# A change to a kernel

A Trainium2 kernel in Tile for eight cores. Each change is traced through the code before it is run; then its result is given, and at the end why.

## The inputs

From the reference program:

~~~python
D_MODEL = 1024
BATCH = 1
SEQ = 256
DEPTH = 2
HEAD_DIM = 64
N_HEADS_SB = 8
N_HEADS_RET = 8
N_HEADS_SWA = 16
N_KV_SWA = 4
WINDOW = 128
Q_BLOCK = 128
RET_CHUNK = 128
ROPE_THETA = 10000.0
N_GROUPS = 4
EXPERTS_PER_GROUP = 8
N_EXPERTS = N_GROUPS * EXPERTS_PER_GROUP
TOP_K_IN_GROUP = 2
D_EXPERT = 512
MOE_BLOCK = 256
EPS = 1e-6
W_SB = N_HEADS_SB * HEAD_DIM
W_RET = N_HEADS_RET * HEAD_DIM
IN_AB = 3 * W_SB + 4 * W_RET
OUT_AB = W_SB + W_RET
W_Q_SWA = N_HEADS_SWA * HEAD_DIM
W_KV_SWA = N_KV_SWA * HEAD_DIM
IN_C = W_Q_SWA + 2 * W_KV_SWA
N_EVEN = (DEPTH + 1) // 2
N_ODD = DEPTH // 2
kernel_name = 'hybrid_sb_retnet_swa_hmoe'
_drawn_inputs = setup_float32
def setup_float32(seed: int = 0) -> dict:
    key = jax.random.key(0)
    ks = jax.random.split(key, 20)
    f32 = jnp.float32
    nrm = lambda k, shape, fan_in: jax.random.normal(k, shape, f32) * (fan_in ** -0.5)
    return {
        'x': jax.random.normal(ks[0], (BATCH, SEQ, D_MODEL), f32),
        'attn_norm_g': 1.0 + 0.02 * jax.random.normal(ks[1], (DEPTH, D_MODEL), f32),
        'ffn_norm_g': 1.0 + 0.02 * jax.random.normal(ks[2], (DEPTH, D_MODEL), f32),
        'w_in_ab': nrm(ks[3], (N_EVEN, D_MODEL, IN_AB), D_MODEL),
        'w_out_ab': nrm(ks[4], (N_EVEN, OUT_AB, D_MODEL), OUT_AB),
        'ret_gn_g': 1.0 + 0.02 * jax.random.normal(ks[5], (N_EVEN, W_RET), f32),
        'w_in_c': nrm(ks[6], (N_ODD, D_MODEL, IN_C), D_MODEL),
        'b_in_c': 0.02 * jax.random.normal(ks[7], (N_ODD, IN_C), f32),
        'sinks': 0.5 * jax.random.normal(ks[8], (N_ODD, N_HEADS_SWA), f32),
        'w_out_c': nrm(ks[9], (N_ODD, W_Q_SWA, D_MODEL), W_Q_SWA),
        'b_out_c': 0.02 * jax.random.normal(ks[10], (N_ODD, D_MODEL), f32),
        'w_group': nrm(ks[11], (DEPTH, D_MODEL, N_GROUPS), D_MODEL),
        'w_expert_router': nrm(ks[12], (DEPTH, D_MODEL, N_EXPERTS), D_MODEL),
        'w_gate': nrm(ks[13], (DEPTH, N_EXPERTS, D_MODEL, D_EXPERT), D_MODEL),
        'w_up': nrm(ks[14], (DEPTH, N_EXPERTS, D_MODEL, D_EXPERT), D_MODEL),
        'w_down': nrm(ks[15], (DEPTH, N_EXPERTS, D_EXPERT, D_MODEL), D_EXPERT),
        'final_norm_g': 1.0 + 0.02 * jax.random.normal(ks[16], (D_MODEL,), f32),
    }
def setup_float32(seed=0):
    import zlib
    import numpy as np
    out = dict(_drawn_inputs(seed))
    spreads = {}
    factors = {'sinks': 4.896, 'final_norm_g': 2.864}
    for name, (base, spread) in spreads.items():
        noise = np.random.default_rng([zlib.crc32(name.encode()), seed]).standard_normal(out[name].shape)
        drawn = base * np.exp(spread * noise) if base else spread * noise
        out[name] = __import__('jax').numpy.asarray(drawn.astype(out[name].dtype))
    for name, factor in factors.items():
        out[name] = (out[name] * factor).astype(out[name].dtype)
    return out
def setup_inputs():
    return {k: jnp.asarray(v).astype(jnp.bfloat16) for k, v in setup_float32(0).items()}
~~~

## The kernel

This version passes the check below.

~~~python
import numpy as np
import ml_dtypes
from concourse import mybir
import concourse.bass as bass
AL = ("core_a", "core_b", "hbm")
BF = mybir.dt.bfloat16
F32 = mybir.dt.float32
F16 = mybir.dt.float16
AF = mybir.ActivationFunctionType
OP = mybir.AluOpType
AX = mybir.AxisListType
ALL = [list(range(8))]
NEG = -1.0e30
EPS = 1e-6
NBUF = 28
FLIGHT = 3
EXTRA_ENGINES = (mybir.EngineType.PE, mybir.EngineType.Activation, mybir.EngineType.DVE, mybir.EngineType.Pool,
                 mybir.EngineType.SP)
def input_shard_spec():
    return {
        "w_gate": (None, AL, None, None),
        "w_up": (None, AL, None, None),
        "w_down": (None, AL, None, None),
        "w_out_c": (None, AL, None),
    }
def _tables():
    P = 128
    i = np.arange(P)
    ident = np.eye(P)
    negu = np.where(i[:, None] >= i[None, :], -1.0, 0.0)
    lstrict = np.where(i[:, None] < i[None, :], 1.0, 0.0)
    perm = np.zeros((P, P))
    for o in range(P):
        b, r = divmod(o, 64)
        if r < 32:
            perm[b * 64 + r + 32, o] = -1.0
        else:
            perm[b * 64 + r - 32, o] = 1.0
    iota1 = np.broadcast_to(np.arange(1, 33)[None, :], (P, 32))
    strict = np.where(i[:, None] < i[None, :], 0.0, NEG)
    zero = np.zeros((P, P))
    sbmask = np.concatenate([strict, zero, strict], 1)
    causal = np.where(i[None, :] <= i[:, None], 0.0, NEG)
    prev = np.where(i[None, :] > i[:, None], 0.0, NEG)
    swmask = np.concatenate([causal, prev, causal], 1)
    pos = np.arange(256, dtype=np.float64)
    inv = 10000.0 ** (-np.arange(0, 64, 2, dtype=np.float64) / 64)
    ang = pos[:, None] * inv[None, :]
    cos = np.tile(np.cos(ang).T, (4, 1))
    sin = np.tile(np.sin(ang).T, (4, 1))
    blk = np.zeros((P, P))
    blk[64:, 64:] = 1.0 / 64
    tokid = i // 32 % 2 * 16 + i % 16
    same = (tokid[:, None] == tokid[None, :]) * 1.0
    tsel = (tokid[:, None] == np.arange(32)[None, :]) * 1.0
    e4 = np.zeros((P, P))
    for j in range(4):
        e4[j] = (i // 64 * 2 + i // 16 % 2 == j) * 1.0
    parts = [("ident", ident), ("negu", negu), ("lstrict", lstrict), ("perm", perm),
             ("iota1", iota1), ("sbmask", sbmask), ("swmask", swmask), ("blk", blk), ("same", same), ("tsel", tsel), ("e4", e4)]
    offs, o = {}, 0
    for n, a in parts:
        offs[n] = (o, a.shape[1])
        o += a.shape[1]
    tab = np.concatenate([a for _, a in parts], 1).astype(ml_dtypes.bfloat16)
    tab16 = np.concatenate([ident, cos, sin], 1).astype(np.float16)
    dec = np.zeros((8, P, 384))
    for h in range(8):
        lg = np.log(1.0 - 2.0 ** (-5.0 - h))
        q = np.arange(256)
        d0 = q[None, :] - i[:, None]
        dd = np.where(d0 >= 0, np.exp(lg * np.maximum(d0, 0)), 0.0)
        dec[h] = np.concatenate([dd, dd[:, :128]], 1)
    return tab, offs, dec.reshape(8 * P, 384).astype(np.float16), tab16
def kernel(tc, ins, outs):
    nc = tc.nc
    tab_np, offs, dec_np, t16_np = _tables()
    t16_d = nc.inline_tensor(t16_np, name="ctab16")
    tab_d = nc.inline_tensor(tab_np, name="ctab")
    dec_d = nc.inline_tensor(dec_np, name="cdec")
    sync_dep = mybir.DependencyInfo(mybir.DependencyClass.Sync, mybir.DependencyReason.DATA)
    V, S, G, T = nc.vector, nc.scalar, nc.gpsimd, nc.tensor
    with tc.sbuf_pool(name="cst", bufs=1) as cst, tc.sbuf_pool(name="wk", bufs=1) as wk_, \
         tc.sbuf_pool(name="ring", bufs=NBUF) as ring, tc.psum_pool(name="ps", bufs=8) as psp:
        def bank(shape, dt=F32):
            return psp.tile(shape, dt, name="bank", tag="bank")
        def after(a_, b_):
            tc.add_manual_dep(a_.ins, b_.ins.name, sync_dep, reason="order on the engine")
        class WK:
            def tile(self, shape, dt, name, tag=None, **kw):
                n = int(np.prod(shape[1:])) * (4 if dt == F32 else 2)
                if tag is not None:
                    return wk_.tile(shape, dt, name=name, tag=tag)
                if n <= 256:
                    return wk_.tile(shape, dt, name=name)
                if n <= 1024:
                    return wk_.tile(shape, dt, name=name, tag="t1", bufs=12)
                if n <= 2048:
                    return wk_.tile(shape, dt, name=name, tag="t2", bufs=7)
                return wk_.tile(shape, dt, name=name, tag="t4", bufs=2)
        wk = WK()
        pid = nc.sync.partition_id()
        pida = nc.scalar.partition_id()
        pidg = nc.gpsimd.partition_id()
        tab = cst.tile([128, tab_np.shape[1]], BF, name="tab")
        S.preload_act_table_set("natural_log_exp_and_others")
        nc.scalar.dma_start(out=tab[:, 0:128], in_=tab_d[:, 0:128])
        ra = cst.tile([8, 128], BF, name="ra")
        nc.scalar.dma_start(out=ra[:], in_=ins["attn_norm_g"][0].rearrange("(k p) -> k p", p=128))
        gnb = cst.tile([128, 1], BF, name="gnb")
        nc.scalar.dma_start(out=gnb[64:128, :], in_=ins["ret_gn_g"][0, bass.ds(pida * 64, 64)].rearrange("(p o) -> p o", o=1))
        x_sb = ring.tile([128, 2, 1024], BF, name="x_sb", tag="wp")
        xv = ins["x"][0].rearrange("(n p) d -> p n d", p=128)
        nc.sync.dma_start(out=x_sb[:, 0], in_=xv[:, 0])
        nc.scalar.dma_start(out=x_sb[:, 1], in_=xv[:, 1])
        win = [ring.tile([128, 8, 4 - i, 64], BF, name=f"win{i}", tag="wp") for i in range(2)]
        wv = ins["w_in_ab"][0].rearrange("(k p) (s h e) -> p k s h e", p=128, s=7, h=8)
        for s_, slot in ((0, 0), (3, 1), (1, 2), (4, 3), (2, 4), (5, 5), (6, 6)):
            nc.sync.dma_start(out=win[slot // 4][:, :, slot % 4].unsqueeze(2), in_=wv[:, :, s_, bass.ds(pid, 1), :])
        nc.sync.dma_start(out=tab[:, 128:], in_=tab_d[:, 128:])
        t16 = cst.tile([128, 640], F16, name="t16")
        nc.sync.dma_start(out=t16[:], in_=t16_d[:, :])
        id16, cosv, sinv = t16[:, 0:128], t16[:, 128:384], t16[:, 384:640]
        dec = cst.tile([128, 384], F16, name="dec")
        nc.sync.dma_start(out=dec[:], in_=dec_d[bass.ds(pid * 128, 128), :])
        wo = cst.tile([128, 1024], BF, name="wo")
        nc.sync.dma_start(out=wo[0:64, :], in_=ins["w_out_ab"][0, bass.ds(pid * 64, 64), :])
        nc.sync.dma_start(out=wo[64:128, :], in_=ins["w_out_ab"][0, bass.ds(pid * 64 + 512, 64), :])
        def C(n):
            o, w = offs[n]
            return tab[:, o:o + w]
        ident = C("ident")
        rows = cst.tile([64, 128], BF, name="rows")
        V.memset(rows[:], 0.0)
        G.dma_start(out=rows[16:32, :], in_=ins["ffn_norm_g"][:, :].rearrange("l (k p) -> (l k) p", p=128))
        xo = cst.tile([128, 256], BF, name="xo")
        for hf in range(2):
            for n in range(2):
                for j in range(2):
                    o_, c_ = 64 * hf + 32 * n + 16 * j, 512 * hf + 256 * j
                    G.dma_start(out=xo[o_:o_ + 16, :], in_=ins["x"][0, bass.ds(pidg * 16 + 128 * n, 16), c_:c_ + 256])
        rq = cst.tile([4, 5, 256], BF, name="rq")
        for v, src in enumerate((ins["ffn_norm_g"][0], ins["attn_norm_g"][1], ins["ffn_norm_g"][1], ins["final_norm_g"][:], ins["b_out_c"][0])):
            G.dma_start(out=rq[:, v], in_=src.rearrange("(j c) -> j c", j=4))
        G.dma_start(out=rows[48:49, :], in_=ins["b_in_c"][:, bass.ds(pidg * 128, 128)])
        kvg = pidg // 2
        G.dma_start(out=rows[49:50, 0:64], in_=ins["b_in_c"][:, bass.ds(kvg * 64 + 1024, 64)])
        G.dma_start(out=rows[49:50, 64:128], in_=ins["b_in_c"][:, bass.ds(kvg * 64 + 1024, 64)])
        bv = cst.tile([1, 64], BF, name="bv")
        G.dma_start(out=bv[:], in_=ins["b_in_c"][:, bass.ds(kvg * 64 + 1280, 64)])
        sinkb = cst.tile([128, 2], BF, name="sinkb")
        G.dma_start(out=sinkb[:], in_=ins["sinks"][0, bass.ds(pidg * 2, 2)].partition_broadcast(128))
        wrb = cst.tile([128, 2, 8, 36], BF, name="wrb")
        epsb = cst.tile([128, 1], F32, name="epsb")
        V.memset(epsb[:], EPS)
        onesb = cst.tile([128, 128], BF, name="onesb")
        V.memset(onesb[:], 1.0)
        ones32 = cst.tile([128, 128], F32, name="ones32")
        V.memset(ones32[:], 1.0)
        negones = cst.tile([128, 128], BF, name="negones")
        V.memset(negones[:], -1.0)
        def rsqrt(out, in_, scale, tmp):
            S.activation(tmp, in_, AF.Ln, bias=epsb[0:in_.shape[0]] if in_.shape[0] < 128 else epsb[:], scale=scale)
            S.activation(out, tmp, AF.Exp, scale=-0.5)
        wpieces = {}
        stream = []
        def queued(d, gate=None):
            if len(stream) >= FLIGHT:
                tc.add_manual_dep(d.ins, stream[-FLIGHT].ins.name, sync_dep, reason="limit weight DMAs in flight")
            if gate is not None:
                after(d, gate)
            stream.append(d)
        def load_piece(l, mat, a, b, gate=None, es=(0, 4)):
            if (l, mat, a, b) not in wpieces:
                wpieces[(l, mat, a, b)] = ring.tile([128, 4, 512], BF, name="wp", tag="wp")
            t = wpieces[(l, mat, a, b)]
            es = slice(*es)
            if mat == "d":
                src = ins["w_down"][l].rearrange("e (k p) (h f) -> p k h e f", p=128, h=2)[:, a, b]
            else:
                src = ins["w_gate" if mat == "g" else "w_up"][l].rearrange("e (k p) f -> p k e f", p=128)[:, a]
            queued(nc.sync.dma_start(out=t[:, es], in_=src[:, es]), gate)
        hT = ring.tile([128, 8, 256], F16, name="hT", tag="wp")
        wqc = cst.tile([128, 8, 128], BF, name="wqc")
        wkc = cst.tile([128, 8, 2, 64], BF, name="wkc")
        wvc = cst.tile([128, 8, 64], BF, name="wvc")
        woc = cst.tile([128, 1024], BF, name="woc")
        kv = pid // 2
        wgn = cst.tile([8, 2, 512], BF, name="wgn")
        def load_router():
            nc.sync.dma_start(out=wgn[:], in_=ins["w_group"].rearrange("l (k p) g -> k l (p g)", k=8))
            for l in range(2):
                nc.sync.dma_start(out=wrb[:, l, :, 4:36], in_=ins["w_expert_router"][l].rearrange("(k p) g -> p k g", p=128))
        wcv = ins["w_in_c"][0].rearrange("(k p) c -> p k c", p=128)
        def load_cq():
            queued(nc.sync.dma_start(out=wqc[:], in_=wcv[:, :, bass.ds(pid * 128, 128)]))
        def load_ckv():
            queued(nc.sync.dma_start(out=wkc[:, :, 0, :], in_=wcv[:, :, bass.ds(kv * 64 + 1024, 64)]))
            queued(nc.sync.dma_start(out=wvc[:], in_=wcv[:, :, bass.ds(kv * 64 + 1280, 64)]))
        def load_woc():
            queued(nc.sync.dma_start(out=woc[:], in_=ins["w_out_c"][0]))
        plan = []
        for l in range(2):
            for m_ in "gu":
                plan += [(l, m_, k, 0) for k in range(8)]
            plan += [(l, "d", fc, h_) for h_ in range(2) for fc in range(4)]
        def loads(n, gate=None):
            for _ in range(n):
                if plan:
                    p_ = plan.pop(0)
                    load_piece(*p_, gate=gate, es=(2, 4) if p_ in wpieces else (0, 4))
        loads(4)
        load_router()
        loads(7)
        pva = bank([128, 8], BF)
        T.transpose(pva[:], ra[:], ident[0:8, 0:8])
        gac = cst.tile([128, 8], F32, name="gac")
        V.tensor_copy(gac[:], pva[:])
        ss = wk.tile([128, 2], F32, name="ss")
        junk = wk.tile([128, 1024], BF, name="junk", tag="rcv")
        rs = wk.tile([128, 2], F32, name="rs")
        ms = wk.tile([128, 2], F32, name="ms")
        gat = gac[:].unsqueeze(2)
        for n in range(2):
            pt = bank([128, 8, 128], BF)
            for k in range(8):
                T.transpose(pt[:, k], x_sb[:, n, k * 128:(k + 1) * 128], ident)
            V.tensor_tensor(hT[:, 0:5, n * 128:(n + 1) * 128], pt[:, 0:5], gat[:, 0:5].to_broadcast([128, 5, 128]), op=OP.mult)
            for k in range(5, 8):
                S.activation(hT[:, k, n * 128:(n + 1) * 128], pt[:, k], AF.Copy, scale=gac[:, k:k + 1])
        for n in range(2):
            S.activation(junk[:], x_sb[:, n], AF.Square, accum_out=ss[:, n:n + 1])
        rsqrt(rs[:], ss[:], 1.0 / 1024, ms[:])
        dg = wk.tile([128, 2, 128], F32, name="dg")
        for n in range(2):
            V.tensor_scalar_mul(dg[:, n], ident, rs[:, n:n + 1])
        prb = bank([128, 256])
        T.matmul(prb[:], lhsT=ones32[:], rhs=dg[:].rearrange("p n c -> p (n c)"), start=True, stop=True)
        rb = wk.tile([128, 256], F32, name="rb")
        S.activation(rb[:], prb[:], AF.Copy)
        pqk = bank([128, 2, 256])
        for gi in range(2):
            for k in range(8):
                T.matmul(pqk[:, gi], lhsT=win[0][:, k, 2 * gi:2 * gi + 2], rhs=hT[:, k], start=(k == 0), stop=(k == 7))
        qkb = wk.tile([128, 2, 256], F16, name="qkb")
        V.scalar_tensor_tensor(qkb[:, 0], pqk[:, 0], 0.125, rb[:], op0=OP.mult, op1=OP.mult)
        V.tensor_tensor(qkb[:, 1], pqk[:, 1], rb[:], op=OP.mult)
        qs = qkb[0:64, 0]
        pvv = bank([128, 2, 2, 64])
        for n in range(2):
            for k in range(8):
                T.matmul(pvv[:, n], lhsT=hT[:, k, n * 128:(n + 1) * 128], rhs=win[1][:, k, 0:2], start=(k == 0), stop=(k == 7))
        pg = bank([128, 256])
        for k in range(8):
            last_mm = T.matmul(pg[64:128, :], lhsT=win[1][:, k, 2, :], rhs=hT[:, k], start=(k == 0), stop=(k == 7))
        gnf = cst.tile([128, 1], F32, name="gnf")
        G.tensor_copy(gnf[64:128, :], gnb[64:128, :])
        pz = bank([128, 384])
        T.matmul(pz[:], lhsT=ident, rhs=C("sbmask"), start=True, stop=False)
        T.matmul(pz[:, 0:256], lhsT=qkb[0:64, 1, 0:128], rhs=qs, start=False, stop=False)
        T.matmul(pz[:, 256:384], lhsT=qkb[0:64, 1, 128:256], rhs=qs[:, 128:256], start=False, stop=True)
        zc = wk.tile([128, 384], F32, name="zc")
        V.tensor_scalar_min(zc[:], pz[:], 40.0)
        ze = wk.tile([128, 384], F32, name="ze")
        S.activation(ze[:], zc[:], AF.Exp)
        zl = wk.tile([128, 384], F32, name="zl")
        S.activation(zl[:], ze[:], AF.Ln, bias=1.0)
        sp = wk.tile([128, 384], F16, name="sp")
        V.tensor_tensor(sp[:], zl[:], pz[:], op=OP.max)
        T.matmul(pz[:, 0:256], lhsT=C("negu"), rhs=sp[:, 0:256], start=False, stop=False, skip_group_check=True)
        T.matmul(pz[:, 128:256], lhsT=negones[:], rhs=sp[:, 256:384], start=False, stop=False, skip_group_check=True)
        T.matmul(pz[:, 256:384], lhsT=C("negu"), rhs=sp[:, 256:384], start=False, stop=True, skip_group_check=True)
        wz = wk.tile([128, 384], F16, name="wz")
        S.activation(wz[:], pz[:], AF.Exp)
        va = wk.tile([128, 2, 64], F16, name="va")
        vr = wk.tile([128, 2, 64], F16, name="vr")
        vmean = wk.tile([128, 2], F32, name="vmean")
        V.tensor_reduce(vmean[:], pvv[:, :, 1, :], axis=AX.X, op=OP.add)
        vms = wk.tile([128, 2], F32, name="vms")
        V.tensor_scalar_mul(vms[:], vmean[:], 1.0 / 64)
        for n in range(2):
            S.activation(va[:, n], pvv[:, n, 0, :], AF.Copy, scale=rs[:, n:n + 1])
            V.tensor_scalar(vr[:, n], pvv[:, n, 1, :], vms[:, n:n + 1], rs[:, n:n + 1], op0=OP.subtract, op1=OP.mult)
        prot = bank([128, 2, 256])
        T.matmul(prot[64:128], lhsT=C("perm")[64:128, 64:128], rhs=qkb[64:128], start=True, stop=True)
        t1 = wk.tile([128, 2, 256], F16, name="t1")
        V.tensor_tensor(t1[64:128], qkb[64:128], cosv[64:128].unsqueeze(1).to_broadcast([64, 2, 256]), op=OP.mult)
        t2 = wk.tile([128, 2, 256], F16, name="t2")
        V.tensor_tensor(t2[64:128], prot[64:128], sinv[64:128].unsqueeze(1).to_broadcast([64, 2, 256]), op=OP.mult)
        qkr = wk.tile([128, 2, 256], F16, name="qkr")
        V.tensor_tensor(qkr[64:128], t1[64:128], t2[64:128], op=OP.add)
        pi = bank([128, 384])
        T.matmul(pi[:, 0:256], lhsT=qkr[64:128, 1, 0:128], rhs=qkr[64:128, 0], start=True, stop=True)
        T.matmul(pi[:, 256:384], lhsT=qkr[64:128, 1, 128:256], rhs=qkr[64:128, 0, 128:256], start=True, stop=True)
        ar = wk.tile([128, 384], F16, name="ar")
        V.tensor_tensor(ar[:], pi[:], dec[:], op=OP.mult)
        po = bank([128, 256])
        T.matmul(po[64:128, :], lhsT=vr[:, 0], rhs=ar[:, 0:256], start=True, stop=False)
        T.matmul(po[64:128, 128:256], lhsT=vr[:, 1], rhs=ar[:, 256:384], start=False, stop=True)
        poa = bank([128, 256])
        T.matmul(poa[0:64, :], lhsT=va[:, 0], rhs=wz[:, 0:256], start=True, stop=False)
        last_pv = T.matmul(poa[0:64, 128:256], lhsT=va[:, 1], rhs=wz[:, 256:384], start=False, stop=True)
        gg = wk.tile([128, 256], F32, name="gg")
        V.tensor_tensor(gg[64:128], pg[64:128], rb[64:128], op=OP.mult)
        gc = wk.tile([128, 256], F32, name="gc")
        V.tensor_scalar_max(gc[64:128], gg[64:128], -40.0)
        ge = wk.tile([128, 256], F32, name="ge")
        S.activation(ge[64:128], gc[64:128], AF.Exp, scale=-1.0)
        gl = wk.tile([128, 256], F32, name="gl")
        S.activation(gl[64:128], ge[64:128], AF.Ln, bias=1.0)
        gr_ = wk.tile([128, 256], F32, name="gr_")
        S.activation(gr_[64:128], gl[64:128], AF.Exp, scale=-1.0)
        gs = wk.tile([128, 256], F32, name="gs")
        V.scalar_tensor_tensor(gs[64:128], gg[64:128], gnf[64:128, :], gr_[64:128], op0=OP.mult, op1=OP.mult)
        sq = wk.tile([128, 256], BF, name="sq")
        S.activation(sq[64:128], po[64:128], AF.Square)
        pvr = bank([128, 256])
        T.matmul(pvr[64:128], lhsT=C("blk")[64:128, 64:128], rhs=sq[64:128], start=True, stop=True)
        vv = wk.tile([128, 256], F32, name="vv")
        rv = wk.tile([128, 256], F32, name="rv")
        S.activation(vv[64:128], pvr[64:128], AF.Ln, bias=epsb[64:128])
        S.activation(rv[64:128], vv[64:128], AF.Exp, scale=-0.5)
        gs2 = wk.tile([128, 256], F32, name="gs2")
        V.tensor_tensor(gs2[64:128], gs[64:128], rv[64:128], op=OP.mult)
        cat = wk.tile([128, 256], F16, name="cat")
        V.tensor_tensor(cat[64:128], po[64:128], gs2[64:128], op=OP.mult)
        S.activation(cat[0:64], poa[0:64], AF.Copy)
        pv = bank([128, 64], BF)
        tp_ = T.transpose(pv[:], rows[:], ident[0:64, 0:64])
        after(tp_, last_pv)
        cols = cst.tile([128, 64], F32, name="cols")
        V.tensor_copy(cols[:], pv[:])
        prq = [bank([128, 2, 256]) for _ in range(3)]
        gq = cst.tile([128, 5, 256], BF, name="gq")
        for v in range(5):
            T.matmul(prq[v // 2][:, v % 2], lhsT=C("e4")[0:4, :], rhs=rq[:, v], start=True, stop=True)
        for v in range(3):
            S.activation(gq[:, 2 * v:min(2 * v + 2, 5)], prq[v][:, 0:(2 if v < 2 else 1)], AF.Copy)
        h_own = cst.tile([128, 256], F32, name="h_own0")
        G.tensor_copy(h_own[:], xo[:])
        same32 = cst.tile([128, 128], F32, name="same32")
        G.tensor_scalar_mul(same32[:], C("same"), 1.0 / 1024)
        tsel32 = cst.tile([128, 32], F32, name="tsel32")
        G.tensor_copy(tsel32[:], C("tsel"))
        id32 = cst.tile([128, 128], F32, name="id32")
        G.tensor_copy(id32[:], ident)
        pwg = bank([128, 2, 4, 8], BF)
        for l in range(2):
            wgv = wgn[:, l].rearrange("k (p g) -> k g p", g=4)
            for g_ in range(4):
                after(T.transpose(pwg[:, l, g_], wgv[:, g_], ident[0:8, 0:8]), last_pv)
        V.tensor_copy(wrb[:, :, :, 0:4], pwg[:].rearrange("p l g k -> p l k g"))
        wrg = cst.tile([128, 2, 8, 36], F32, name="wrg")
        for l in range(2):
            G.tensor_tensor(wrg[:, l], wrb[:, l], cols[:, 16 + 8 * l:24 + 8 * l].unsqueeze(2).to_broadcast([128, 8, 36]), op=OP.mult)
        def feed(where, gate):
            if where == "ao0":
                loads(3, gate)
                load_ckv()
            elif where == "mask0":
                loads(10, gate)
                load_cq()
                load_woc()
            elif where == "moe0":
                loads(3, gate)
                load_piece(*plan[0], gate=gate, es=(0, 2))
            elif where == "at1":
                loads(10, gate)
            elif where == "ao1":
                loads(3, gate)
                load_piece(*plan[0], gate=gate, es=(0, 2))
            elif where == "mask1":
                loads(24, gate)
        def reduce_scatter(part_fn, name, res):
            rcv = wk.tile([128, 8, 256], F16, name="rcv_" + name, tag="rcv")
            snds = []
            for hf in range(2):
                snd = wk.tile([128, 2, 512], F16, name=f"snd{hf}_" + name, tag=f"snd{hf}")
                mm, bs, add = part_fn(hf)
                if add is None:
                    V.tensor_copy(snd[:, 0], bs[0][:])
                else:
                    V.tensor_tensor(snd[:, 0], bs[0][:], add, op=OP.add)
                ev = S.activation(snd[:, 1], bs[1][:], AF.Copy)
                snds.append(snd)
            feed(name, ev)
            acc = bank([128, 256])
            after(T.matmul(acc[:], lhsT=id32[:], rhs=res[:], start=True, stop=False, skip_group_check=True), mm)
            with tc.collective(replica_groups=ALL, shared_outs=[rcv[:]], sems=2) as cc:
                incs = [cc.remote_dma_broadcast_einops(rcv[64 * hf:64 * hf + 64], snds[hf][:], remote_sem=cc.sems[hf],
                                                       rearrange="R (S q) n (j c) -> S (n j q) R c", sizes={"q": 16, "j": 2})
                        for hf in range(2)]
                for hf in range(2):
                    cc.wait_inc(cc.sems[hf], incs[hf], acquire=[rcv[64 * hf:64 * hf + 64]])
            for hf in range(2):
                hs_ = slice(64 * hf, 64 * hf + 64)
                for R in range(8):
                    T.matmul(acc[hs_], lhsT=id16[hs_, hs_], rhs=rcv[hs_, R], start=False, stop=(R == 7), skip_group_check=True)
            return acc
        def attn_out(w, name, res):
            def fo(hf):
                bs = [bank([128, 512]) for _ in range(2)]
                for n in range(2):
                    mm = T.matmul(bs[n][:], lhsT=cat[:, n * 128:(n + 1) * 128], rhs=w[:, hf * 512:(hf + 1) * 512], start=True, stop=True)
                return mm, bs, None
            return reduce_scatter(fo, name, res)
        def norm_q(h, v, name, dt=F16):
            jk = wk.tile([128, 256], BF, name="jk_" + name)
            sq_ = wk.tile([128, 1], F32, name="sq_" + name)
            S.activation(jk[:], h[:], AF.Square, accum_out=sq_[:])
            pss = bank([128, 1])
            T.matmul(pss[:], lhsT=same32[:], rhs=sq_[:], start=True, stop=True)
            rstd = wk.tile([128, 1], F32, name="rstd_" + name)
            vs = wk.tile([128, 1], F32, name="vs_" + name)
            rsqrt(rstd[:], pss[:], 1.0, vs[:])
            xn = wk.tile([128, 256], dt, name="xn_" + name)
            V.scalar_tensor_tensor(xn[:], h[:], rstd[:], gq[:, v], op0=OP.mult, op1=OP.mult)
            return xn, sq_
        GATHER = "R (h n j q) c -> S (R q) h n j c"
        ones_f = cst.tile([128, 1], F16, name="ones_f")
        G.memset(ones_f[:], 1.0)
        def extra_round(l, f, pos, gt, ext):
            V.tensor_scalar_add(pos[:], pos[:], -32.0)
            sel = wk.tile([128, 2, 4, 32], F16, name=f"xsel{l}", tag="xsel")
            V.tensor_tensor(sel[:], pos[:].unsqueeze(3).to_broadcast([128, 2, 4, 32]),
                            C("iota1").unsqueeze(1).unsqueeze(1).to_broadcast([128, 2, 4, 32]), op=OP.is_equal)
            xg = wk.tile([128, 8, 128], F16, name=f"xxg{l}", tag="xg")
            for half in range(2):
                b = bank([128, 4, 128])
                for kk in range(4):
                    k = half * 4 + kk
                    for n in range(2):
                        T.matmul(b[:, kk], lhsT=f[:, k // 4, n, k // 2 % 2, k % 2 * 128:k % 2 * 128 + 128], rhs=sel[:, n],
                                 start=(n == 0), stop=(n == 1))
                V.tensor_copy(xg[:, 4 * half:4 * half + 4], b[:])
            gu = []
            for m_ in "gu":
                b = bank([128, 512])
                for k in range(8):
                    for j in range(4):
                        T.matmul(b[32 * j:32 * j + 32], lhsT=xg[:, k, 32 * j:32 * j + 32], rhs=wpieces[(l, m_, k, 0)][:, j],
                                 start=(k == 0), stop=(k == 7), tile_position=(0, 32 * j))
                gu.append(b)
            hs = wk.tile([128, 512], F16, name=f"xhs{l}", tag="xhs")
            S.activation(hs[:], gu[0][:], AF.Silu)
            hh = wk.tile([128, 512], F16, name=f"xhh{l}", tag="xhh")
            V.tensor_tensor(hh[:], hs[:], gu[1][:], op=OP.mult)
            pht = bank([128, 4, 128], F16)
            for c in range(4):
                T.transpose(pht[:, c], hh[:, c * 128:(c + 1) * 128], id16)
            hTt = wk.tile([128, 4, 128], F16, name=f"xhT{l}", tag="xhT")
            V.tensor_copy(hTt[:], pht[:])
            sw = wk.tile([128, 2, 4, 32], F16, name=f"xsw{l}", tag="xsw")
            V.tensor_tensor(sw[:], sel[:], gt[:].unsqueeze(3).to_broadcast([128, 2, 4, 32]), op=OP.mult)
            pst = bank([128, 2, 128], F16)
            for n in range(2):
                T.transpose(pst[:, n], sw[:, n], id16)
            swT = wk.tile([128, 256], F16, name=f"xswT{l}", tag="xswT")
            V.tensor_copy(swT[:], pst[:].rearrange("c n q -> c (n q)"))
            for half in range(2):
                py = bank([128, 512])
                for fc in range(4):
                    for j in range(4):
                        T.matmul(py[32 * j:32 * j + 32], lhsT=hTt[:, fc, 32 * j:32 * j + 32],
                                 rhs=wpieces[(l, "d", fc, half)][:, j], start=(fc == 0), stop=(fc == 3), tile_position=(0, 32 * j))
                ysb = wk.tile([128, 512], F16, name=f"xys{l}{half}", tag="xhh")
                V.tensor_copy(ysb[:], py[:])
                for n in range(2):
                    b = bank([128, 512])
                    T.matmul(b[:], lhsT=swT[:, n * 128:(n + 1) * 128], rhs=ysb[:], start=True, stop=True)
                    ex = ext[:, n, half * 512:(half + 1) * 512]
                    V.tensor_tensor(ex, b[:], ex, op=OP.add)
        def moe(l, h, h_sb):
            ext = wk.tile([128, 2, 1024], F16, name=f"ext{l}", tag="ext")
            z_ = G.memset(ext[:], 0.0)
            if l == 1:
                after(z_, at1_ev)
            def t(shape, nm, dt=F32):
                return wk.tile(shape, dt, name=f"{nm}{l}")
            pht_ = bank([128, 2, 128])
            for i in range(2):
                T.transpose(pht_[:, i], h_sb[:, i * 128:(i + 1) * 128], id32[:])
            hr_T = t([128, 2, 2, 2, 32], "hrT")
            for i in range(2):
                V.tensor_copy(hr_T[:, i].rearrange("p h j (n q) -> p h j n q", n=2),
                              pht_[:, i].rearrange("p (h n j q) -> p h j n q", h=2, n=2, j=2))
            pl = bank([32, 64])
            for m in range(8):
                T.matmul(pl[:, 0:36], lhsT=hr_T[:, m % 2, m // 4, m // 2 % 2], rhs=wrg[:, l, m], start=(m == 0), stop=(m == 7))
            xn, sqs = norm_q(h, 2 * l, f"moe{l}")
            f = wk.tile([128, 2, 2, 2, 256], F16, name=f"f{l}", tag="f")
            mk = wk.tile([128, 2, 4], F16, name=f"mk{l}")
            gt = wk.tile([128, 2, 4], F32, name=f"gt{l}")
            gm = wk.tile([32, 32], F32, name=f"gm{l}")
            prt = bank([32, 1])
            T.matmul(prt[:], lhsT=tsel32[:], rhs=sqs[:], start=True, stop=True)
            rtok_ = t([32, 2], "rtok")
            rsqrt(rtok_[:, 0:1], prt[:], 1.0 / 1024, rtok_[:, 1:2])
            rtok = rtok_[:, 0:1]
            L = t([32, 36], "L")
            V.tensor_copy(L[:], pl[:, 0:36])
            gmax = t([32, 1], "gmax")
            V.tensor_reduce(gmax[:], L[:, 0:4], axis=AX.X, op=OP.max)
            ohb = t([32, 4], "ohb")
            V.tensor_scalar(ohb[:], L[:, 0:4], gmax[:], NEG, op0=OP.is_lt, op1=OP.mult)
            lem = t([32, 32], "lem")
            V.tensor_tensor(lem[:].rearrange("t (g e) -> t g e", g=4), L[:, 4:36].rearrange("t (g e) -> t g e", g=4),
                            ohb[:].unsqueeze(2).to_broadcast([32, 4, 8]), op=OP.add)
            m8 = t([32, 8], "m8")
            feed(f"mask{l}", V.max(m8[:], lem[:]))
            mown = t([32, 32], "mown", F16)
            V.tensor_scalar(mown[:], lem[:], m8[:, 1:2], None, op0=OP.is_ge)
            nb = t([32, 2], "nb")
            V.scalar_tensor_tensor(nb[:, 0:1], gmax[:], -1.0, rtok, op0=OP.mult, op1=OP.mult)
            V.scalar_tensor_tensor(nb[:, 1:2], m8[:, 0:1], -1.0, rtok, op0=OP.mult, op1=OP.mult)
            ge_ = t([32, 4], "ge")
            gsum = t([32, 1], "gsum")
            S.activation(ge_[:], L[:, 0:4], AF.Exp, bias=nb[:, 0:1], scale=rtok, accum_out=gsum[:])
            ee = t([32, 32], "ee")
            S.activation(ee[:], lem[:], AF.Exp, bias=nb[:, 1:2], scale=rtok)
            em = t([32, 32], "em")
            es = t([32, 1], "es")
            V.scalar_tensor_tensor(em[:], lem[:], m8[:, 1:2], ee[:], op0=OP.is_ge, op1=OP.mult, accum_out=es[:])
            den = t([32, 1], "den")
            V.tensor_tensor(den[:], es[:], gsum[:], op=OP.mult)
            rec = t([32, 1], "rec")
            V.reciprocal(rec[:], den[:])
            V.tensor_scalar_mul(gm[:], em[:], rec[:])
            with tc.collective(replica_groups=ALL, shared_outs=[f[:], mk[:], gt[:]], sems=3) as cc:
                r0, r1, r2 = cc.sems
                i0 = cc.remote_dma_broadcast_einops(f[:], xn[:], remote_sem=r0, repeat=GATHER, sizes={"q": 16, "j": 2, "h": 2})
                i1 = cc.remote_dma_broadcast_einops(mk[:], mown[:], remote_sem=r1, rearrange="R (n q) (S e) -> S (R q) n e",
                                                    sizes={"q": 16, "e": 4})
                i2 = cc.remote_dma_broadcast_einops(gt[:], gm[:], remote_sem=r2, rearrange="R (n q) (S e) -> S (R q) n e",
                                                    sizes={"q": 16, "e": 4})
                cc.wait_inc(r1, i1, acquire=[mk[:]])
                cc.wait_inc(r0, i0, acquire=[f[:]])
                cc.wait_inc(r2, i2, acquire=[gt[:]])
            msk = mk
            pp = bank([128, 2, 4])
            T.matmul(pp[:], lhsT=C("lstrict"), rhs=msk[:], start=True, stop=False)
            T.matmul(pp[:, 1], lhsT=onesb[:], rhs=msk[:, 0], start=False, stop=True)
            pos = t([128, 2, 4], "pos")
            V.scalar_tensor_tensor(pos[:], pp[:], 1.0, msk[:], op0=OP.add, op1=OP.mult)
            sel = t([128, 2, 4, 32], "sel", F16)
            V.tensor_tensor(sel[:], pos[:].unsqueeze(3).to_broadcast([128, 2, 4, 32]),
                            C("iota1").unsqueeze(1).unsqueeze(1).to_broadcast([128, 2, 4, 32]), op=OP.is_equal)
            pc = bank([1, 4])
            for n in range(2):
                T.matmul(pc[:], lhsT=ones_f[:, 0:1], rhs=msk[:, n], start=(n == 0), stop=(n == 1))
            cm = t([1, 2], "cm")
            V.tensor_reduce(cm[:, 0:1], pc[:], axis=AX.X, op=OP.max)
            V.tensor_scalar(cm[:, 1:2], cm[:, 0:1], 1.0 / 32, -1.0 / 32 - 0.484375, op0=OP.mult, op1=OP.add)
            V.tensor_scalar_max(cm[:, 1:2], cm[:, 1:2], 0.0)
            nri = wk.tile([1, 1], mybir.dt.int32, name=f"nri{l}")
            V.tensor_copy(nri[:], cm[:, 1:2])
            nr = nc.values_load(nri[0:1, 0:1], engines=EXTRA_ENGINES, min_val=0, max_val=7)
            with tc.If(nr > 0):
                with tc.For_i(0, nr, 1):
                    extra_round(l, f, pos, gt, ext)
            xg = wk.tile([128, 8, 128], F16, name=f"xg{l}", tag="xg")
            for half in range(2):
                b = bank([128, 4, 128])
                for kk in range(4):
                    k = half * 4 + kk
                    for n in range(2):
                        T.matmul(b[:, kk], lhsT=f[:, k // 4, n, k // 2 % 2, k % 2 * 128:k % 2 * 128 + 128], rhs=sel[:, n], start=(n == 0), stop=(n == 1))
                if half == 0:
                    xg_ev = V.tensor_copy(xg[:, 0:4], b[:])
                else:
                    S.activation(xg[:, 4:8], b[:], AF.Copy)
            hgp = bank([128, 512])
            for k in range(8):
                for j in range(4):
                    T.matmul(hgp[32 * j:32 * j + 32], lhsT=xg[:, k, 32 * j:32 * j + 32], rhs=wpieces[(l, "g", k, 0)][:, j],
                             start=(k == 0), stop=(k == 7), tile_position=(0, 32 * j))
            hup = bank([128, 512])
            for k in range(8):
                for j in range(4):
                    up_last = T.matmul(hup[32 * j:32 * j + 32], lhsT=xg[:, k, 32 * j:32 * j + 32], rhs=wpieces[(l, "u", k, 0)][:, j],
                             start=(k == 0), stop=(k == 7), tile_position=(0, 32 * j))
            sw = t([128, 2, 4, 32], "sw", F16)
            after(V.tensor_tensor(sw[:], sel[:], gt[:].unsqueeze(3).to_broadcast([128, 2, 4, 32]), op=OP.mult), xg_ev)
            pst = bank([128, 2, 128], F16)
            for n in range(2):
                after(T.transpose(pst[:, n], sw[:, n], id16), up_last)
            swT = t([128, 256], "swT", F16)
            V.tensor_copy(swT[:], pst[:].rearrange("c n q -> c (n q)"))
            hs = t([128, 512], "hs")
            si = S.activation(hs[:], hgp[:], AF.Silu)
            after(S.preload_act_table_set("natural_log_exp_and_others"), si)
            hh = t([128, 512], "hh", F16)
            V.tensor_tensor(hh[:], hs[:], hup[:], op=OP.mult)
            hTt = t([128, 4, 128], "hTt", F16)
            for c2 in range(2):
                pht = bank([128, 2, 128], F16)
                for c in range(2):
                    T.transpose(pht[:, c], hh[:, (2 * c2 + c) * 128:(2 * c2 + c + 1) * 128], id16)
                if c2 == 0:
                    V.tensor_copy(hTt[:, 0:2], pht[:])
                else:
                    S.activation(hTt[:, 2:4], pht[:], AF.Copy)
            ysb = t([128, 2, 512], "ysb", F16)
            bs4 = [[bank([128, 512]) for _ in range(2)] for _ in range(2)]
            for half in range(2):
                T.matmul(bs4[half][1][:], lhsT=id16, rhs=ext[:, 1, half * 512:(half + 1) * 512], start=True, stop=False)
            def down(half, fcs, py):
                for fc in fcs:
                    for c2 in range(2):
                        for j in range(4):
                            mm = T.matmul(py[c2][32 * j:32 * j + 32], lhsT=hTt[:, fc, 32 * j:32 * j + 32],
                                          rhs=wpieces[(l, "d", fc, half)][:, j, 256 * c2:256 * c2 + 256],
                                          start=(fc == 0), stop=(fc == 3), tile_position=(0, 32 * j))
                            if half == 1 and fc == 3 and c2 == 0 and j == 0:
                                after(mm, comb0)
                return mm
            def ysb_out(half, py):
                V.tensor_copy(ysb[:, half, 0:256], py[0][:])
                S.activation(ysb[:, half, 256:512], py[1][:], AF.Copy)
            def combine(half):
                for n in range(2):
                    mm = T.matmul(bs4[half][n][:], lhsT=swT[:, n * 128:(n + 1) * 128], rhs=ysb[:, half], start=(n == 0), stop=True)
                    if half == 0 and n == 0:
                        after(mm, down_a)
                return mm
            py0 = [bank([128, 256]) for _ in range(2)]
            down(0, range(4), py0)
            ysb_out(0, py0)
            py1 = [bank([128, 256]) for _ in range(2)]
            down_a = down(1, range(3), py1)
            comb0 = combine(0)
            down(1, [3], py1)
            def fcomb(half):
                if half == 1:
                    ysb_out(1, py1)
                    mm = combine(1)
                else:
                    mm = comb0
                return mm, bs4[half], ext[:, 0, half * 512:(half + 1) * 512]
            return reduce_scatter(fcomb, f"moe{l}", h_sb)
        acc = attn_out(wo, "ao0", h_own)
        h1 = cst.tile([128, 256], F32, name="h1")
        V.tensor_copy(h1[:], acc[:])
        acc = moe(0, acc, h1)
        h2 = cst.tile([128, 256], F32, name="h2")
        h2_add = V.tensor_copy(h2[:], acc[:])
        h2b = cst.tile([128, 256], F32, name="h2b")
        G.tensor_tensor(h2b[:], h2[:], gq[:, 4], op=OP.add)
        after(V.tensor_copy(wkc[:, :, 1, :], wkc[:, :, 0, :]), h2_add)
        xn, _ = norm_q(acc, 1, "at1")
        pxt = bank([128, 2, 128], F16)
        for i in range(2):
            T.transpose(pxt[:, i], xn[:, i * 128:(i + 1) * 128], id16)
        xnT = wk.tile([128, 4, 2, 32], F16, name="xnT")
        for n in range(2):
            ev = V.tensor_copy(xnT[:].rearrange("p (h j) i (q n) -> p n h j i q", n=2, h=2)[:, n],
                          pxt[:].rearrange("p i (h n j q) -> p n h j i q", h=2, n=2, j=2)[:, n])
        feed("at1", ev)
        at1_ev = ev
        hT = wk.tile([128, 8, 8, 32], F16, name="hT1")
        with tc.collective(replica_groups=ALL, shared_outs=[hT[:]], sems=1) as cc:
            (r,) = cc.sems
            inc = cc.remote_dma_broadcast_einops(hT[:], xnT[:].rearrange("p k i t -> p (k i) t"), remote_sem=r,
                                                 repeat="R p m t -> S p m R t")
            cc.wait_inc(r, inc, acquire=[hT[:]])
        hTv = hT[:].rearrange("p m r (q n) -> p m n (r q)", n=2)
        pqk = bank([128, 2, 256])
        for k in range(8):
            T.matmul(pqk[:, 0], lhsT=wqc[:, k], rhs=hTv[:, k], start=(k == 0), stop=(k == 7))
        for k in range(8):
            T.matmul(pqk[:, 1], lhsT=wkc[:, k], rhs=hTv[:, k], start=(k == 0), stop=(k == 7))
        pvv = bank([128, 2, 64])
        for n in range(2):
            for k in range(8):
                T.matmul(pvv[:, n], lhsT=hTv[:, k, n], rhs=wvc[:, k], start=(k == 0), stop=False)
            T.matmul(pvv[:, n], lhsT=onesb[:][0:1, :], rhs=bv[:], start=False, stop=True)
        qkb = wk.tile([128, 2, 256], F16, name="qkb1")
        S.activation(qkb[:, 0], pqk[:, 0], AF.Identity, bias=cols[:, 48:49])
        V.tensor_scalar_add(qkb[:, 1], pqk[:, 1], cols[:, 49:50])
        vc = wk.tile([128, 2, 64], F16, name="vc")
        S.activation(vc[:], pvv[:], AF.Copy)
        prot = bank([128, 2, 256])
        T.matmul(prot[:], lhsT=C("perm"), rhs=qkb[:], start=True, stop=True)
        t1 = wk.tile([128, 2, 256], F16, name="t1c")
        V.tensor_tensor(t1[:], qkb[:], cosv.unsqueeze(1).to_broadcast([128, 2, 256]), op=OP.mult)
        t2 = wk.tile([128, 2, 256], F16, name="t2c")
        V.tensor_tensor(t2[:], prot[:], sinv.unsqueeze(1).to_broadcast([128, 2, 256]), op=OP.mult)
        qkr = wk.tile([128, 2, 256], F16, name="qkrc")
        V.tensor_tensor(qkr[:], t1[:], t2[:], op=OP.add)
        sinkf = wk.tile([128, 2], F32, name="sinkf")
        G.tensor_copy(sinkf[:], sinkb[:])
        nsk = wk.tile([128, 2], F32, name="nsk")
        G.tensor_scalar_mul(nsk[:], sinkf[:], -1.0)
        cat = wk.tile([128, 256], F16, name="catc")
        po = bank([128, 256])
        pT = wk.tile([128, 6, 128], F16, name="pT")
        sls = (slice(0, 128), slice(128, 384))
        ps, mx, nneg, esk, psm, dn, rdn, pex, pno = ([None] * 2 for _ in range(9))
        for h in range(2):
            hp = slice(64 * h, 64 * h + 64)
            ps[h] = bank([128, 384])
            T.matmul(ps[h][:], lhsT=ident, rhs=C("swmask"), start=True, stop=False)
            T.matmul(ps[h][:, 0:128], lhsT=qkr[hp, 0, 0:128], rhs=qkr[hp, 1, 0:128], start=False, stop=False)
            T.matmul(ps[h][:, 128:384], lhsT=qkr[hp, 0, 128:256], rhs=qkr[hp, 1, :], start=False, stop=True)
            mx[h], nneg[h], esk[h], psm[h], dn[h], rdn[h] = (wk.tile([128, 2], F32, name=f"{nm_}{h}")
                                                             for nm_ in ("mx", "nneg", "esk", "psm", "dn", "rdn"))
            pex[h] = wk.tile([128, 384], F16, name=f"pex{h}")
            pno[h] = wk.tile([128, 384], F16, name=f"pno{h}")
        for h in range(2):
            V.tensor_reduce(mx[h][:, 0:1], ps[h][:, 0:128], axis=AX.X, op=OP.max)
            V.tensor_reduce(mx[h][:, 1:2], ps[h][:, 128:384], axis=AX.X, op=OP.max)
            V.tensor_scalar(nneg[h][:], mx[h][:], -0.125, nsk[:, h:h + 1], op0=OP.mult, op1=OP.min)
            S.activation(esk[h][:], nneg[h][:], AF.Exp, bias=sinkf[:, h:h + 1])
            for n in range(2):
                S.activation(pex[h][:, sls[n]], ps[h][:, sls[n]], AF.Exp, bias=nneg[h][:, n:n + 1], scale=0.125,
                             accum_out=psm[h][:, n:n + 1])
        for h in range(2):
            V.tensor_tensor(dn[h][:], psm[h][:], esk[h][:], op=OP.add)
            V.reciprocal(rdn[h][:], dn[h][:])
            for n in range(2):
                V.tensor_scalar_mul(pno[h][:, sls[n]], pex[h][:, sls[n]], rdn[h][:, n:n + 1])
            ptr = bank([128, 3, 128], F16)
            for c in range(3):
                T.transpose(ptr[:, c], pno[h][:, c * 128:(c + 1) * 128], id16)
            if h == 0:
                S.activation(pT[:, 0:3], ptr[:], AF.Copy)
            else:
                V.tensor_copy(pT[:, 3:6], ptr[:])
        for h in range(2):
            o = po[64 * h:64 * h + 64]
            T.matmul(o[:, 0:128], lhsT=vc[:, 0], rhs=pT[:, 3 * h], start=True, stop=True)
            T.matmul(o[:, 128:256], lhsT=vc[:, 0], rhs=pT[:, 3 * h + 1], start=True, stop=False)
            T.matmul(o[:, 128:256], lhsT=vc[:, 1], rhs=pT[:, 3 * h + 2], start=False, stop=True)
        V.tensor_copy(cat[:], po[:])
        acc = attn_out(woc, "ao1", h2b)
        h3 = cst.tile([128, 256], F32, name="h3")
        V.tensor_copy(h3[:], acc[:])
        acc = moe(1, acc, h3)
        xn, _ = norm_q(acc, 3, "fin", BF)
        f = [wk.tile([128, 2, 2, 256], BF, name=f"ffin{h}", tag=f"snd{h}") for h in range(2)]
        with tc.collective(replica_groups=ALL, shared_outs=[f[0][:], f[1][:]], sems=2) as cc:
            incs = [cc.remote_dma_broadcast_einops(f[h][:], xn[64 * h:64 * h + 64], remote_sem=cc.sems[h],
                                                   repeat="R (n j q) c -> S (R q) n j c", sizes={"q": 16, "j": 2}) for h in range(2)]
            for h in range(2):
                cc.wait_inc(cc.sems[h], incs[h], acquire=[f[h][:]])
        ov = outs[0][0].rearrange("(n p) (h d) -> p n h d", p=128, h=2)
        for i, eng in ((0, nc.sync), (1, nc.sync)):
            eng.dma_start(out=ov[:, :, i], in_=f[i][:].rearrange("p n j c -> p n (j c)"))
~~~

## The check

Each version is built for the chip and then run in the instruction-level simulator with its race detector on. The run must end, and the outputs must be finite and agree with the reference within bounds. A version can fail by a data race, a semaphore race, a deadlock, NaN or inf, wrong values, a read of memory that it has not written, or a refusal by the build. The simulator fills memory that was never written with NaN and refuses most reads of bytes that still belong to an earlier tile. Tile gives a tile its slot at its first write; tiles of one tag take their slots in the order in which the code first writes them, while other ready work may be reordered; a deadlock over slots is found when the kernel is built. The race detector takes semaphore waits and drains, with what follows from them, as order. Queue order serves between TensorE's matmuls and transposes, except in the row-tile case below; on another engine it does not order a compute instruction's write after an earlier compute instruction's read, whatever the distance. It also counts as data races, when nothing orders them, two engines on one PSUM bank and 32-partition quadrant, reads included; two matmuls from different row tiles of one tiling mode into one bank and quadrant; and two Pool instructions in which different Q7 cores both read or both write the same 16 partitions, the cores being counted from each operand's start partition. A wait on an engine's compute instruction covers its earlier compute instructions. Most reads of SBUF or PSUM bytes last written under another tensor's name are refused, padding included.

## Change 1, to the kernel above

~~~diff
--- before.py
+++ after.py
@@ -94,7 +94,7 @@
                 if n <= 256:
                     return wk_.tile(shape, dt, name=name)
                 if n <= 1024:
-                    return wk_.tile(shape, dt, name=name, tag="t1", bufs=12)
+                    return wk_.tile(shape, dt, name=name, tag="t1", bufs=11)
                 if n <= 2048:
                     return wk_.tile(shape, dt, name=name, tag="t2", bufs=7)
                 return wk_.tile(shape, dt, name=name, tag="t4", bufs=2)
@@ -404,6 +404,13 @@
                     mm = T.matmul(bs[n][:], lhsT=cat[:, n * 128:(n + 1) * 128], rhs=w[:, hf * 512:(hf + 1) * 512], start=True, stop=True)
                 return mm, bs, None
             return reduce_scatter(fo, name, res)
+        def warm(n, first):
+            b = bank([128, 512])
+            for i_ in range(n):
+                mm = T.matmul(b[:], lhsT=ident, rhs=tab[:, 128:640], start=True, stop=True)
+                if i_ == 0:
+                    after(mm, first)
+            return mm
         def norm_q(h, v, name, dt=F16):
             jk = wk.tile([128, 256], BF, name="jk_" + name)
             sq_ = wk.tile([128, 1], F32, name="sq_" + name)
@@ -424,7 +431,7 @@
             sel = wk.tile([128, 2, 4, 32], F16, name=f"xsel{l}", tag="xsel")
             V.tensor_tensor(sel[:], pos[:].unsqueeze(3).to_broadcast([128, 2, 4, 32]),
                             C("iota1").unsqueeze(1).unsqueeze(1).to_broadcast([128, 2, 4, 32]), op=OP.is_equal)
-            xg = wk.tile([128, 8, 128], F16, name=f"xxg{l}", tag="xg")
+            xg = wk.tile([128, 8, 128], F16, name=f"xxg{l}", tag="xxg")
             for half in range(2):
                 b = bank([128, 4, 128])
                 for kk in range(4):
@@ -486,7 +493,7 @@
                               pht_[:, i].rearrange("p (h n j q) -> p h j n q", h=2, n=2, j=2))
             pl = bank([32, 64])
             for m in range(8):
-                T.matmul(pl[:, 0:36], lhsT=hr_T[:, m % 2, m // 4, m // 2 % 2], rhs=wrg[:, l, m], start=(m == 0), stop=(m == 7))
+                lg_mm = T.matmul(pl[:, 0:36], lhsT=hr_T[:, m % 2, m // 4, m // 2 % 2], rhs=wrg[:, l, m], start=(m == 0), stop=(m == 7))
             xn, sqs = norm_q(h, 2 * l, f"moe{l}")
             f = wk.tile([128, 2, 2, 2, 256], F16, name=f"f{l}", tag="f")
             mk = wk.tile([128, 2, 4], F16, name=f"mk{l}")
@@ -538,7 +545,7 @@
                 cc.wait_inc(r2, i2, acquire=[gt[:]])
             msk = mk
             pp = bank([128, 2, 4])
-            T.matmul(pp[:], lhsT=C("lstrict"), rhs=msk[:], start=True, stop=False)
+            after(T.matmul(pp[:], lhsT=C("lstrict"), rhs=msk[:], start=True, stop=False), warm(6, lg_mm))
             T.matmul(pp[:, 1], lhsT=onesb[:], rhs=msk[:, 0], start=False, stop=True)
             pos = t([128, 2, 4], "pos")
             V.scalar_tensor_tensor(pos[:], pp[:], 1.0, msk[:], op0=OP.add, op1=OP.mult)
@@ -554,21 +561,23 @@
             V.tensor_scalar_max(cm[:, 1:2], cm[:, 1:2], 0.0)
             nri = wk.tile([1, 1], mybir.dt.int32, name=f"nri{l}")
             V.tensor_copy(nri[:], cm[:, 1:2])
-            nr = nc.values_load(nri[0:1, 0:1], engines=EXTRA_ENGINES, min_val=0, max_val=7)
-            with tc.If(nr > 0):
-                with tc.For_i(0, nr, 1):
-                    extra_round(l, f, pos, gt, ext)
             xg = wk.tile([128, 8, 128], F16, name=f"xg{l}", tag="xg")
             for half in range(2):
                 b = bank([128, 4, 128])
                 for kk in range(4):
                     k = half * 4 + kk
                     for n in range(2):
-                        T.matmul(b[:, kk], lhsT=f[:, k // 4, n, k // 2 % 2, k % 2 * 128:k % 2 * 128 + 128], rhs=sel[:, n], start=(n == 0), stop=(n == 1))
+                        gather_mm = T.matmul(b[:, kk], lhsT=f[:, k // 4, n, k // 2 % 2, k % 2 * 128:k % 2 * 128 + 128], rhs=sel[:, n], start=(n == 0), stop=(n == 1))
                 if half == 0:
                     xg_ev = V.tensor_copy(xg[:, 0:4], b[:])
                 else:
                     S.activation(xg[:, 4:8], b[:], AF.Copy)
+            lds, (nr,) = nc.values_load_multi_w_load_instructions(nri[0:1, 0:1], engines=EXTRA_ENGINES, min_val=0, max_val=7)
+            for ld in lds:
+                after(ld, gather_mm)
+            with tc.If(nr > 0):
+                with tc.For_i(0, nr, 1):
+                    extra_round(l, f, pos, gt, ext)
             hgp = bank([128, 512])
             for k in range(8):
                 for j in range(4):
~~~

### Trace

1. The hunks, in order.
   - Tag `t1` goes from 12 to 11 slots of 1024 bytes.
   - A new helper `warm(n, first)` takes one `bank` tile [128,512] F32 (2048 bytes, one PSUM bank) and issues `n` matmuls into it. The first is ordered after `first`, and the last is returned.
   - In `extra_round`, `xg` moves from tag `xg` to tag `xxg` (8·128·2 = 2048 bytes, one slot).
   - The router matmuls are named `lg_mm`, so the last (m = 7) is kept.
   - The first matmul into `pp` is wrapped as `after(T.matmul(pp...), warm(6, lg_mm))`.
   - The register load, `tc.If` and `tc.For_i` move below the gather. The loads are ordered after `gather_mm`.

2. Space. The pools come close to the limit, so they are added up in bytes per partition, small tiles rounded up to 32.
   - `cst`: `tab` has 1728 columns (3456); `t16` 1280, `dec` 768; `wo`, `wqc`, `wkc`, `woc` and `wgn` 2048 each; `rq` and `gq` 2560 each; `wrg` 2304, `wrb` 1152, `wvc` 1024; `h_own` and the four `h` tiles 1024 each; the rest small. Total about 34240.
   - `wk`: `t1` 11·1024 = 11264, `t2` 14336, `t4` 8192. The named tags (`rcv`, `snd0`, `snd1`, `xsel`, `xg`, `xxg`, `xhs`, `xhh`, `xhT`, `xsw`, `xswT`, `ext`, `f`) come to 25088, and the small tiles to about 4192. Total 63072.
   - `ring`: 28·4096 = 114688.
   - Sum 212000. The Trainium skill's SBUF page leaves 224 − 16, about 208 KiB. It fits by about 800 bytes. With 12 slots the sum would be 213024, which explains the first hunk.

3. Does `t1` with 11 slots lock up? Live tiles are counted at first writes.
   - Layer 0 attention: when `qkr` is written, `rb`, `qkb`, `wz`, `t1` and `t2` are still held, so 6 with `qkr`. In the gate chain `gg` to `gs2`, each link frees its predecessor, so fewer than 8 are held.
   - `moe`: `hrT`, the `jk` tile, `xn`, `sel`, `sw`, `swT`, `hh` and `hTt` give at most about 5 together, since `hrT` ends at the router matmuls and `xn` at its send.
   - Layer 1 attention: `pex0`, `pex1`, `pno0`, `pno1` and `cat` make 5, plus at most a few of `qkb1`, `t1c`, `t2c` and `qkrc`.
   - None reaches 11, so the smaller tag closes without a cycle.

4. `xxg`. Who writes it before it is read? `V.tensor_copy(xg[:, 4 * half:4 * half + 4], b[:])` for halves 0 and 1 fills all 8 chunks before the `gu` matmuls. The move needs a separate slot: the main `xg` is now written before the conditional block and read after it by `hgp` and `hup`. With one shared slot, the block would need `xg` while its readers still lay beyond the block. The separate tag removes that.

5. Values across the moved block. `extra_round` changes `pos` by `V.tensor_scalar_add(pos[:], pos[:], -32.0)`. Does the main path read `pos` afterwards? The main `sel` is formed from `pos` before the block, and `sw` uses `sel` and `gt`, neither of which the block writes. `ext` is still first read at `bs4[half][1]`, after the block. The results are unaffected by the move. `gather_mm` is the last gather matmul, earlier in code than the loads. The body of `values_load_multi_w_load_instructions` is not printed, so nothing is concluded about what it returns.

6. Operands of `warm`. `tab[:, 128:640]` is 512 BF columns, inside 1728 and loaded by `tab[:, 128:]`. `ident` is BF [128,128]. The output is 512 fp32, one bank, which the Trainium skill's PSUM page allows for one matmul. All six use `start=True` and the same whole-array tile, so there is no row-tile conflict. The tile is never read, so it is released after its last write. The operands are legal.

7. Order of emission at the call:
   `after(T.matmul(pp[:], lhsT=C("lstrict"), rhs=msk[:], start=True, stop=False), warm(6, lg_mm))`.
   Python evaluates arguments left to right.
   - First `T.matmul(pp...)` is traced. This is the first write of the `pp` tile.
   - Then `warm` runs: `b = bank([128, 512])`, then six matmuls into `b`. Trip 0 adds `after(mm, lg_mm)`; trips 1 to 4 add nothing; trip 5 is returned.
   - Then `after` itself runs, calling `tc.add_manual_dep(a_.ins, b_.ins.name, ...)` with a = the `pp` matmul and b = warm's trip 5.

   Direction: `queued` calls the same function with `d.ins` and the name of `stream[-FLIGHT]`, the older DMA, to limit DMAs in flight. The first argument therefore waits for the second. The `pp` matmul waits for a matmul traced after it.

8. Is a wait on a later-traced instruction harmless here, because ready work may be reordered? `warm` needs only `lg_mm` and `tab`, so by data alone its matmuls could be moved ahead. But `pp` and `b` are both `tag="bank"` tiles. Tiles of one tag receive their slots at first writes, and those first writes keep the code's order.
   - In code order, `pp`'s first write (the wrapped matmul) precedes `b`'s first write (warm trip 0).
   - Slot order: warm trip 0 may not precede the `pp` matmul.
   - Manual edge: the `pp` matmul may not precede warm trip 5, which is in the same tile as trip 0 and follows it.

   So `pp` needs trip 5, trip 5 needs `b`'s slot, and `b`'s slot needs `pp` to be written first. That is a closed cycle. A free bank does not break it, because order rather than shortage blocks `b`.

9. Do the other `after` calls share this shape? `after(T.matmul(acc...), mm)` names `mm` from `part_fn`, traced before. `after(T.transpose(pst...), up_last)` names an earlier matmul. In `down`, `after(mm, comb0)` is reached only in `down(1, [3], py1)`, after `comb0 = combine(0)`. `after(ld, gather_mm)` and the call inside `warm` name earlier instructions. All of these point backwards in code order; only the `pp` line points forwards.

10. Weighing. Space and the `t1` count hold, and the moved block keeps its values. The forward edge at `pp` stands on every schedule and is met in layer 0's `moe`, when slots are given out at build, before any simulated instruction. A remaining doubt is whether the builder could place warm's bank ahead of `pp`; the stated slot order says it cannot. Forecast: a deadlock over the `bank` slots, found at build.

Verdict before the run: it deadlocks (chance of passing: 14 in 100).

### Result

The version deadlocked.

~~~text
concourse.bass_interp.DeadlockException: Deadlock detected!
Core 0, ins I-553, InstMatmult from kernel.py::548 deadlocked waiting for instruction I-560, InstMatmult from kernel.py::410 to start in instruction I-553
Core 0, ins I-555, InstMatmult from kernel.py::410 deadlocked waiting for instruction I-553, InstMatmult from kernel.py::548 to start in instruction I-555
Core 0, ins I-556, InstMatmult from kernel.py::410 deadlocked waiting for instruction I-555, InstMatmult from kernel.py::410 to start in instruction I-556
Core 0, ins I-556, InstMatmult from kernel.py::410 deadlocked waiting for instruction I-553, InstMatmult from kernel.py::548 to start in instruction I-556
Core 0, ins I-557, InstMatmult from kernel.py::410 deadlocked waiting for instruction I-556, InstMatmult from kernel.py::410 to start in instruction I-557
Core 0, ins I-559, InstMatmult from kernel.py::410 deadlocked waiting for instruction I-553, InstMatmult from kernels/tile_own_3
~~~

## Trying a fix

Steps 7 and 8 found this. I-553 (line 548) is the first matmul into pp; I-555 to I-560 (line 410) are warm's six. I-553 waits for I-560, while I-555 and I-556 name I-553. The I-559 line is cut. A repair must trace warm first.

~~~diff
--- before.py
+++ after.py
@@ -546,5 +546,6 @@
             msk = mk
             pp = bank([128, 2, 4])
-            after(T.matmul(pp[:], lhsT=C("lstrict"), rhs=msk[:], start=True, stop=False), warm(6, lg_mm))
+            warm_mm = warm(6, lg_mm)
+            after(T.matmul(pp[:], lhsT=C("lstrict"), rhs=msk[:], start=True, stop=False), warm_mm)
             T.matmul(pp[:, 1], lhsT=onesb[:], rhs=msk[:, 0], start=False, stop=True)
             pos = t([128, 2, 4], "pos")
~~~

The six warm matmuls and the first write of their bank now precede the pp matmul in code, so the manual edge points backwards and agrees with slot order. No tile is added, so the space total and the 11 slots of t1 stay as they were. Warm's bank needs no reader to be released. The remaining risk is a fault that the deadlock hid, such as one in the moved conditional block or its register loads. Chance of passing: 88 in 100.

The patched version passed the check.

The run confirms that tracing `warm` first clears the deadlock, and that 11 slots of `t1` and the moved block pass; the patched version was not run on a chip. The patch cures the fault. It adds no dependency and gives up no part of the change. "A repair must trace warm first" is too strong: dropping the manual edge would also break the cycle, but would lose the intended order.

## Why change 1 failed

The rule that decides, from the code and the message, is that a manual dependency must not point at an instruction that already has to follow its holder. The message does not give the reason for the waits on the `pp` matmul; slot order of tag `bank` is the likely one, and another ordering edge may contribute. Before the change, the `pp` matmul had no manual edge, and `warm` did not exist.

On a chip. The build stops while the instructions are being ordered, so no program exists and nothing reaches a chip.

The trace in hindsight. The forecast was right, and its cause is the one reported. Steps 7 and 8 decided it. Step 8's return edge through slot order is a likely reading, since the message prints the waits but not their reason.

Step 3 is false at "each link frees its predecessor": `gg` is read again by the `gs` line, so it stays held while `gc`, `ge`, `gl` and `gr_` are written. Its bound for `t1` does not rest on that clause alone, and the patched version passes with 11 slots.

Step 3 also counts `qkb` as held when `qkr` is written, although its last readers, the `prot` matmul and the `t1` line, come before; this only overcounts.

Step 5 is false where it says that `ext` is first read at `bs4[half][1]`: when the block runs, `extra_round` already reads it in `V.tensor_tensor(ex, b[:], ex, op=OP.add)`. Its conclusion stands, because the main path's first read of `ext` still comes after the block.

Step 10's doubt whether warm's bank could be placed ahead of `pp` is settled: it was not.

To carry over. When a helper that emits instructions is called inside the argument list of an ordering call, write out the trace order of the arguments. Check that the dependency does not point at an instruction that must itself follow its holder, as one traced later can, above all where both write tiles of one tag.
